# A change to a kernel

A Trainium2 kernel in Tile. Each change is traced through the code before it is run; then its result is given, and at the end why.

## The inputs

From the reference program:

~~~python
D_MODEL = 1024
BATCH = 1
SEQ = 1024
DEPTH = 2
GRID_W = 64
CTX_LEN = 256
MIX_WIDTH = D_MODEL
GROUP_WIDTH = MIX_WIDTH // 4
Q_BLOCK = 128
ROPE_BASE = 10000.0
EPS = 1e-6
MLA_HEADS = 4
MLA_NOPE = 64
MLA_ROPE = 32
MLA_V = GROUP_WIDTH // MLA_HEADS
MLA_Q_RANK = 192
MLA_KV_RANK = 128
GQA_HEADS = 4
GQA_KV_HEADS = 2
GQA_HEAD_DIM = GROUP_WIDTH // GQA_HEADS
SSM_GROUP = 16
SSM_GROUPS = GROUP_WIDTH // SSM_GROUP
SSM_STATE = 64
HY_WIDTH = GROUP_WIDTH
HY_ORDER = 2
HY_EMB = 33
HY_BANDS = (HY_EMB - 1) // 2
HY_HIDDEN = 64
HY_CONV = 3
HY_FAST_DECAY = 0.3
HY_SLOW_DECAY = 1.5
HY_DECAY_TARGET = 1e-2
MLA_COLS = MLA_Q_RANK + MLA_KV_RANK + MLA_ROPE + GROUP_WIDTH
GQA_COLS = (GQA_HEADS + 2 * GQA_KV_HEADS) * GQA_HEAD_DIM + GROUP_WIDTH
SSM_COLS = 2 * GROUP_WIDTH
HY_COLS = (HY_ORDER + 1) * HY_WIDTH + GROUP_WIDTH
IN_COLS = MLA_COLS + GQA_COLS + SSM_COLS + HY_COLS
kernel_name = 'hybrid_parallel_group_dit_block'
~~~

The reference program's inputs, by name, type and shape:

~~~text
x: float32 [1, 1024, 1024]
c: float32 [1, 1024]
ctx: float32 [1, 256, 1024]
c_ctx: float32 [1024]
w_mod: float32 [2, 1024, 3072]
b_mod: float32 [2, 3072]
g_pre: float32 [2, 1024]
g_post: float32 [2, 1024]
w_in: float32 [2, 1024, 2912]
w_out: float32 [2, 1024, 1024]
mla_g_cq: float32 [2, 192]
mla_w_uq: float32 [2, 192, 384]
mla_g_ckv: float32 [2, 128]
mla_w_ukv: float32 [2, 128, 512]
gqa_g_q: float32 [2, 64]
gqa_g_k: float32 [2, 64]
ssm_lambda_re: float32 [2, 2, 16, 64]
ssm_lambda_im: float32 [2, 2, 16, 64]
ssm_log_step: float32 [2, 2, 16]
ssm_b_re: float32 [2, 2, 16, 64, 16]
ssm_b_im: float32 [2, 2, 16, 64, 16]
ssm_c_re: float32 [2, 2, 16, 16, 64]
ssm_c_im: float32 [2, 2, 16, 16, 64]
ssm_d: float32 [2, 256]
ssm_glu_w: float32 [2, 256, 256]
ssm_glu_b: float32 [2, 256]
hy_conv_w: float32 [2, 3, 768]
hy_conv_b: float32 [2, 768]
hy_f_w1: float32 [2, 33, 64]
hy_f_b1: float32 [2, 64]
hy_f_freq1: float32 [2, 64]
hy_f_w2: float32 [2, 64, 64]
hy_f_b2: float32 [2, 64]
hy_f_freq2: float32 [2, 64]
hy_f_w3: float32 [2, 64, 1024]
hy_bias: float32 [2, 2, 256]
~~~

## The kernel

This version passes the check below. Parts that the changes do not touch are left out, as marked.

~~~python
import math
from contextlib import ExitStack
from functools import partial
import numpy as np
import concourse.bass as bass
import concourse.tile as tile
from concourse import mybir
from concourse._compat import with_exitstack
F32 = mybir.dt.float32
F32R = mybir.dt.float32r
I32 = mybir.dt.int32
AF = mybir.ActivationFunctionType
ALU = mybir.AluOpType
AX = mybir.AxisListType
PSUM = bass.MemoryType.PSUM
DRAM = bass.MemoryType.DRAM
ADD, SUB, MUL = ALU.add, ALU.subtract, ALU.mult
MAGIC = 12582912.0
R2 = 0.7071067811865476
EPS = 1e-6
MLA_SCALE = 96.0 ** -0.5
GQA_SCALE = 0.125
def _consts():
    f4 = np.float32
    C = {}
# ... lines 26 to 28 left out
    row = (n // 64).astype(np.float64)
# ... lines 30 to 48 left out
    C["bsel"] = bs
    C["eps"] = np.array([64 * EPS] * 4 + [EPS] * 2 + [96 * EPS, EPS], f4)
    j = np.arange(1024)
    lat = 8 * (j % 128) + j // 128
    j = np.arange(256)
    ctx = 8 * (j % 32) + j // 32
    feats, dec = [], []
    max_decay = math.log(1e-2) / 0.3
    min_decay = math.log(1e-2) / 1.5
    deltas = np.abs(np.linspace(min_decay, max_decay, 256, dtype=f4))
    for nn, order in ((1024, lat), (256, ctx)):
        tt = np.linspace(0.0, 1.0, nn, dtype=f4)[:, None]
        om = (2.0 * math.pi * np.arange(nn, dtype=f4)[:, None] / nn).astype(f4)
        bands = np.linspace(1e-4, 15, 16, dtype=f4)[None, :]
        ph = (bands * om).astype(f4).astype(np.float64)
        z = np.concatenate([tt, np.cos(ph), -np.sin(ph)], -1).astype(f4)
# ... lines 65 to 72 stand in the diff
    ph = ((4 * m + 1) * (8 * c + t)) % 4096
    ang = ph * (np.pi / 2048)
    C["dftf"] = np.ascontiguousarray(np.stack([np.cos(ang), -np.sin(ang)], 1).astype(f4))
    e = np.stack([np.cos(ang), -np.sin(ang)], 0) / 1024.0
    C["dfti"] = np.ascontiguousarray(e.transpose(3, 0, 2, 1).astype(f4))
    m, jj = np.meshgrid(np.arange(256), np.arange(256), indexing="ij")
    ph = ((4 * m + 1) * ctx[jj]) % 1024
    ang = ph * (np.pi / 512)
    full = np.stack([np.cos(ang), -np.sin(ang)], 0)
    f = full.transpose(2, 0, 1).reshape(2, 128, 2, 256)
    C["cdf"] = np.ascontiguousarray(f.transpose(1, 0, 2, 3).astype(f4))
# ... lines 84 to 94 stand in the diff
    L = {}
# ... lines 96 to 102 stand in the diff
    L["g_pre"] = ca(I["g_pre"].reshape(2, 8, 128).transpose(0, 2, 1))
    L["g_post"] = ca(I["g_post"])
    w = I["w_in"].reshape(2, 8, 128, 2912).transpose(0, 2, 1, 3)
    def blocks(colsets):
        return ca(np.stack([w[:, :, :, cs] for cs in colsets], 1))
    ar = np.arange
    hy = 1888
    ss = [1376, 1504]
    ss += [hy + comp * 256 + hf * 128 for hf in range(2) for comp in range(3)]
    ss += [352, 480, 1120, 1248, 1632, 1760, hy + 768, hy + 896]
    L["w_col"] = blocks([ar(s, s + 128) for s in ss])
    def halves(n):
        q = n // 4
        return np.concatenate([ar(0, q), ar(2 * q, 3 * q), ar(q, 2 * q), ar(3 * q, n)])
    h64, h32 = halves(64), halves(32)
# ... lines 118 to 132 left out
    g = np.stack([g, np.roll(g, 32, 1)], 2)
    L["gqk"] = ca(np.concatenate([g, g], 1))
    L["lam_re"] = ca(I["ssm_lambda_re"].transpose(0, 1, 3, 2).reshape(2, 128, 16))
    L["lam_im"] = ca(I["ssm_lambda_im"].transpose(0, 1, 3, 2).reshape(2, 128, 16))
    L["log_step"] = ca(I["ssm_log_step"])
    for nm in ("b_re", "b_im"):
        L[nm] = ca(I["ssm_" + nm].transpose(0, 1, 3, 2, 4).reshape(2, 128, 256))
    for nm in ("c_re", "c_im"):
        L[nm] = ca(I["ssm_" + nm].transpose(0, 1, 4, 2, 3).reshape(2, 128, 256))
    L["ssm_d"] = ca(I["ssm_d"].reshape(2, 2, 128).transpose(0, 2, 1))
    L["glu_w"] = ca(I["ssm_glu_w"].reshape(2, 2, 128, 256).transpose(0, 2, 1, 3))
    L["glu_b"] = ca(I["ssm_glu_b"].reshape(2, 2, 128).transpose(0, 2, 1))
    cw = I["hy_conv_w"].reshape(2, 3, 3, 2, 128)
    L["conv_w"] = ca(cw.transpose(0, 4, 2, 3, 1))
    L["conv_b"] = ca(I["hy_conv_b"].reshape(2, 3, 2, 128).transpose(0, 3, 1, 2))
# ... lines 148 to 155 stand in the diff
    def __init__(self, tc, A, out, dbg):
        self.tc, self.nc, self.A, self.out, self.dbg = tc, tc.nc, A, out, dbg or {}
        self.token = None
    def keep(self, ins):
        if self.token:
            self.tc.stamp_issue_order_token(ins.ins, self.token)
    def load(self, out, in_):
        out, in_ = (x.bitcast(F32) if x.dtype == F32R else x for x in (out, in_))
        self.nc.sync.dma_start(out=out, in_=in_)
    store = load
    def pool(self, name, **k):
        return self.tc.tile_pool(name=name, bufs=1, reuse_waits="tile", **k)
    def a(self, name="a"):
        return self.psx.tile([128, 512], F32, tag="a", name=name, bufs=2)
    def b(self, name="b"):
        return self.psx.tile([128, 512], F32, tag="b", name=name, bufs=2)
    def b2(self, name="b2"):
        return self.ps2.tile([128, 1024], F32, tag="b2", name=name)
    def b1(self, name="b1"):
        return self.ps1.tile([128, 512], F32, tag="b1", name=name)
    def f(self, name="f"):
        return self.psf.tile([128, 512], F32, tag="f", name=name)
    def mm(self, out, lhsT, rhs, start=True, stop=True):
        self.keep(self.nc.tensor.matmul(out, lhsT, rhs, start=start, stop=stop))
# ... lines 180 to 183 left out
    def tt(self, out, a, b, op, eng=None):
        self.keep((eng or self.nc.vector).tensor_tensor(out=out, in0=a, in1=b, op=op))
    def stt(self, out, a, s, b, op0, op1):
        self.keep(self.nc.vector.scalar_tensor_tensor(out=out, in0=a, scalar=s, in1=b, op0=op0, op1=op1))
    def ts(self, out, a, s1, s2=None, op0=MUL, op1=ADD, eng=None):
        eng = eng or self.nc.vector
        if s2 is None:
            self.keep(eng.tensor_scalar(out=out, in0=a, scalar1=s1, scalar2=None, op0=op0))
        else:
            self.keep(eng.tensor_scalar(out=out, in0=a, scalar1=s1, scalar2=s2, op0=op0, op1=op1))
    def act(self, out, in_, func=AF.Identity, **k):
        self.keep(self.nc.scalar.activation(out=out, in_=in_, func=func, **k))
    def lo(self, out_lo, src, hi, eng=None):
        self.tt(out_lo, src, hi.bitcast(F32), SUB, eng)
    def tr(self, out, in_):
        p = in_.shape[0]
        self.keep(self.nc.tensor.transpose(out, in_, self.ident[:p, :p]))
    def setup(self, es):
        tc = self.tc
        self.cp = es.enter_context(tc.tile_pool(name="const", bufs=1))
        self.ps1 = es.enter_context(tc.tile_pool(name="ps1", bufs=2, space=PSUM))
        self.psf = es.enter_context(tc.tile_pool(name="psf", bufs=2, space=PSUM))
        self.dram = es.enter_context(tc.tile_pool(name="dram", bufs=1, space=DRAM))
        cp, nc = self.cp, self.nc
        self.ident = cp.tile([128, 128], F32, name="ident")
        self.load(self.ident, self.A["ident"])
        self.nhalf = cp.tile([128, 16], F32, name="nhalf")
        nc.vector.memset(self.nhalf, -0.5)
        self.ones = cp.tile([128, 2], F32, name="ones")
# ... lines 213 to 238 stand in the diff
        gp = P.tile([128, 8], F32, tag="gpre", name="gpre")
# ... lines 240 to 271 stand in the diff
        A = self.A
        if i < 8:
            self.load(dst, A["x"].rearrange("(c t) d -> t c d", t=8)[i])
        else:
            v = A["ctx"].rearrange("(c t) d -> t c d", t=8)
            for q in range(4):
                self.load(dst[q * 32:(q + 1) * 32, :], v[4 * (i - 8) + q])
    def xn_tile(self, P, xt, xn, junk):
        ss = P.tile([128, 1], F32, tag="ss", name="ss", bufs=3)
        self.act(junk, xt, AF.Square, accum_out=ss)
        rs = P.tile([128, 1], F32, tag="rs", name="rs", bufs=3)
        self.rsqrt(rs, ss, 1, 1.0 / 1024)
        self.ts(xn, xt, rs)
    def norm_cols(self, P, tiles, xns, scl, shf, hh, hl):
        w = 0 if tiles[0] < 8 else 1
        n = 128 * len(tiles)
        c0 = tiles[0] * 128
        for k in range(0, 8, 2):
            ps = self.b1("xps").rearrange("p (k n) -> p k n", k=2)
            h = P.tile([128, 2, n], F32, tag="h32", name="h32", bufs=2)
            for j in range(2):
                for q, xn in enumerate(xns):
                    self.tr(ps[:, j, q * 128:(q + 1) * 128], xn[:, (k + j) * 128:(k + j + 1) * 128])
                a, b = scl[:, k + j, w:w + 1], shf[:, k + j, w:w + 1]
                if j:
                    self.ts(h[:, j], ps[:, j], a, b)
                else:
                    self.act(h[:, j], ps[:, j], AF.Identity, scale=a, bias=b)
# ... lines 300 to 319 stand in the diff
        while c0 < n:
            m = min(step if c0 else 512, n - c0)
            ps = self.f("ipc")
            c = slice(c0, c0 + m)
            for k in range(8):
                self.mm3(ps[:, :m], (hi(k), lo(k)), (self.hh[:, k, c], self.hl[:, k, c]), k == 0, k == 7)
            sink(ps, c0, m)
            c0 += m
    def inproj_raw(self, src, n, dst, P):
        def sink(ps, c0, m):
            o = P.tile([128, 512], F32, tag="ipo", name="ipo", bufs=3)
            self.nc.scalar.copy(o[:, :m], ps[:, :m])
            self.store(dst[:, c0:c0 + m], o[:, :m])
        self.inproj_cols(src, n, sink)
    SUMS = {0: (128, 0, 2, 0), 1: (128, 0, 2, 2), 2: (128, 2, 2, 4), 4: (128, 4, 1, 6), 6: (64, 4, 1, 6), 5: (128, 5, 1, 7)}
    def inproj_qkv(self, l, blk, P):
        late = []
        def sink(ps, c0, m):
# ... lines 338 to 343 left out
            sq = P.tile([128, 512], F32, tag="ipo", name="sq", bufs=3)
# ... lines 345 to 348 left out
            nt = len(late)
            q = ps[:, 384:384 + nt * k].rearrange("p (t k) -> p t k", k=k)
            for i, (sq, t) in enumerate(late):
                self.mm(q[:, i], sq[:r, t * 128:t * 128 + 128], self.bsel[:r, s:s + k], i == 0, i == nt - 1)
            late.clear()
            i1 = (c0 + m) // 128
            dst = self.rs[:, i1 - nt:i1, d:d + k]
            if blk == 6:
                self.tt(dst, q, dst, ADD)
            else:
                self.nc.vector.tensor_copy(dst, q)
        self.inproj_cols(self.A["w_qkv"][l, blk], 1280, sink, 384 if blk in self.SUMS else 512)
    def inproj_gate(self, l, g, n, P):
        def sink(ps, c0, m):
            th = P.tile([128, 512], F32, tag="ipo", name="ipt", bufs=3)
            self.act(th[:, :m], ps[:, :m], AF.Tanh, scale=0.5)
# ... lines 365 to 373 stand in the diff
        c1 = 6.28125
        c2 = 0.0019350051879882812
        c3 = 2 * math.pi - c1 - c2
        for c in (c1, c2, c3):
            self.stt(a, q, -c, a, MUL, ADD)
        pi = 3.1415925
        self.ts(a, a, pi, -pi, ALU.min, ALU.max)
        self.act(h, a, AF.Sin)
        return h
    def half_dft8(self, P, pe, po, dst, sub):
        W = 128
        s = P.tile([128, 3, W], F32, tag="hs", name="hs")
        u = P.tile([128, 2, W], F32, tag="hu", name="hu")
        g = P.tile([128, 3, W], F32, tag="hg", name="hg")
        tt, stt = self.tt, self.stt
        tt(s, pe[0][:, 1:4, :], pe[1][:, 3:0:-1, :], ADD)
        tt(u[:, 0, :], pe[0][:, 0, :], pe[1][:, 0, :], ADD)
        tt(u[:, 1, :], pe[0][:, 0, :], pe[1][:, 0, :], SUB)
        tt(g[:, 0, :], s[:, 0, :], s[:, 2, :], ADD)
        tt(g[:, 1, :], s[:, 0, :], s[:, 2, :], SUB)
        tt(g[:, 2, :], u[:, 0, :], s[:, 1, :], ADD)
        tt(s[:, 1, :], u[:, 0, :], s[:, 1, :], SUB)
        tt(dst[:, 0, :], g[:, 2, :], g[:, 0, :], ADD)
        tt(dst[:, 4, :], g[:, 2, :], g[:, 0, :], SUB)
        stt(s[:, 0, :], g[:, 1, :], R2, u[:, 1, :], MUL, ADD)
        stt(s[:, 2, :], g[:, 1, :], -R2, u[:, 1, :], MUL, ADD)
        d = P.tile([128, 3, W], F32, tag="hd", name="hd")
        f = P.tile([128, 2, W], F32, tag="hu", name="hf")[:, 0]
        O = P.tile([128, 3, W], F32, tag="hg", name="hO")
        tt(d, po[0][:, 1:4, :], po[1][:, 3:0:-1, :], SUB)
        tt(O[:, 1, :], d[:, 0, :], d[:, 2, :], SUB)
        tt(f, d[:, 0, :], d[:, 2, :], ADD)
        stt(O[:, 0, :], f, R2, d[:, 1, :], MUL, ADD)
        stt(O[:, 2, :], f, R2, d[:, 1, :], MUL, SUB)
# ... lines 408 to 534 stand in the diff
        s = P.tile([128, 2, 4, W], F32, tag="ds", name="ds")
        d = P.tile([128, 2, 4, W], F32, tag="dd", name="dd")
        tt(d, x[:, :, 0:4], x[:, :, 4:8], SUB, pool)
        tt(s, x[:, :, 0:4], x[:, :, 4:8], ADD)
        yield
        o = out.rearrange("p r t w -> p (r t) w")
        def pair(i, j):
# ... lines 542 to 546 left out
        tt(v, d[:, :, 0], d[:, ::-1, 2], SUB, pool)
        tt(pr, d[:, :, 1], d[:, :, 3], ADD, pool)
        tt(qt, d[:, :, 1], d[:, :, 3], SUB, pool)
# ... lines 550 to 565 left out
    def cmul(self, P, a, b, tags, shape, bufs=1):
# ... lines 567 to 576 left out
        self.act(out, x, AF.Identity, scale=cw[:, 1:2], bias=cb)
# ... lines 578 to 597 left out
    def long_conv(self, P, src, kd, last, sink):
        nc = self.nc
        kt = P.tile([128, 2, 8, 128], F32, tag="lk", name="lk")
        self.load(kt, kd)
        X = P.tile([128, 2, 8, 128], F32, tag="lX", name="lX")
        for part in range(2):
            for h in range(2):
                pd = self.a("ldft").rearrange("p (t c) -> p t c", t=4)
# ... lines 606 to 627 left out
    def hyena(self, l, P, hyD, kD, sc):
        nc = self.nc
        cw, cb = self.hy_taps(l, P, sc)
        self.ff = P.tile([128, 2, 8, 128], F32, name="hff")
# ... lines 632 to 634 left out
        for hf in range(2):
# ... lines 636 to 660 left out
    def hyena_ctx(self, l, P, hyD, kC, sc):
        nc = self.nc
        cw, cb = self.hy_taps(l, P, sc)
        cdf = P.tile([128, 2, 2, 256], F32, name="hcdf")
# ... lines 665 to 684 left out
        src = toks[0]
        for o in range(2):
            kt = P.tile([128, 2, 2, 256], F32, tag="hck", name="hck")
# ... lines 688 to 699 left out
            if o == 0:
                ps = self.b("hco").rearrange("p (a c) -> p a c", a=2)
                for a in range(2):
                    for i in range(4):
                        mt, ri = divmod(i, 2)
# ... lines 705 to 707 left out
                src = z
                yield
            else:
                for hf in range(2):
                    ps = self.b("hco")
                    for i in range(4):
                        mt, ri = divmod(i, 2)
# ... lines 715 to 718 left out
    def ssm_poles(self, l, P, Q):
        nc, A = self.nc, self.A
# ... lines 721 to 724 left out
        tt, ts, stt = self.tt, self.ts, self.stt
# ... lines 726 to 755 left out
        q, th, x, s, cm = t16(), t16(), t16(), t16(), t16()
# ... lines 757 to 788 left out
        mr = t16()
# ... lines 790 to 815 left out
        def cm_b(o, a, b, n, eng=None):
# ... lines 817 to 840 left out
        b0 = P.tile([128, 2, 16, 16], F32, name="b0")
        cw = Q.tile([128, 2, 16, 16], F32, name="cw")
        for ri, nm in enumerate(("re", "im")):
# ... lines 844 to 857 left out
        nc, tt = self.nc, self.tt
# ... lines 859 to 873 left out
        def at(i, m=1):
# ... lines 875 to 890 left out
    def ssm_tables(self, l, P, poles):
        nc, A = self.nc, self.A
        tt, ts, stt = self.tt, self.ts, self.stt
# ... lines 894 to 898 left out
        cp = P.tile([128, 2, 16, 32], F32, name="cpad")
# ... lines 900 to 905 left out
        G = 4
# ... lines 907 to 958 left out
        pad = P.tile([128, 352], F32, tag="sw0", name="pad")
# ... lines 960 to 970 left out
    def ssm(self, l, P, uD, yD, tabs, ctx):
        nc = self.nc
        tt = self.tt
        tD, eD, fD, mD, rho = tabs
        G = 2
        lo, hi = (0, 160) if ctx else (32, 160)
# ... lines 977 to 985 left out
        V, R = states(), readout(0)
# ... lines 987 to 995 left out
        def drive(gc):
# ... lines 997 to 1001 left out
            D = P.tile([128, 2, G, 192], F32, tag="sD", name="sD", bufs=2)
# ... lines 1003 to 1008 left out
        def scan(gc, V, tb, D):
            self.cmul(P, (D[:, 0], D[:, 1]), (tb[:, 0], tb[:, 1]), ("scm0", "scm1"), [128, G, 192], 2)
            nc.gpsimd.memset(V[0:64, :, :, 0:1], 0.0)
            nc.gpsimd.memset(V[64:128, :, :, 191:192], 0.0)
            for g in range(G):
                rb = rho[:, gc * G + g:gc * G + g + 1]
                for ri in range(2):
                    nc.vector.tensor_tensor_scan(V[0:64, ri, g, 1:192], rb[0:64].to_broadcast([64, 191]),
                                                 D[0:64, ri, g, 0:191], initial=0.0, op0=MUL, op1=ADD)
                    nc.vector.tensor_tensor_scan(V[64:128, ri, g, 190::-1], rb[64:128].to_broadcast([64, 191]),
                                                 D[64:128, ri, g, 191:0:-1], initial=0.0, op0=MUL, op1=ADD)
            c0 = P.tile([128, G, 192], F32, tag="scm0", name="sb0", bufs=2)
            c1 = P.tile([128, G, 192], F32, tag="scm1", name="sb1", bufs=2)
            tt(c0, V[:, 0], tb[:, 1], MUL, nc.gpsimd)
            tt(c1, V[:, 1], tb[:, 1], MUL, nc.gpsimd)
            tt(V[:, 0], V[:, 0], tb[:, 0], MUL)
            tt(V[:, 1], V[:, 1], tb[:, 0], MUL)
            tt(V[:, 0], V[:, 0], c1, ADD)
            tt(V[:, 1], V[:, 1], c0, SUB)
            if ctx:
                nc.gpsimd.tensor_copy(V[64:128, :, :, 0:32], V[64:128, :, :, 160:192])
# ... lines 1030 to 1059 left out
        nc, A = self.nc, self.A
# ... lines 1061 to 1068 left out
        for c0 in range(0, N, 256):
# ... lines 1070 to 1095 left out
    def split(self, P, ps, tag, bufs=3):
        r, n = ps.shape
        t = P.tile([128, 2, 256], F32R, tag=tag, name="sp", bufs=bufs)[:r, :, :n]
# ... lines 1099 to 1103 left out
        t = P.tile([128, 4, 128], F32R, tag="pv", name="pv", bufs=2).rearrange("p (m h) d -> p m h d", m=m)
# ... lines 1105 to 1110 left out
        hi = W.tile(shape, F32R, name=name + "h")
        lo = W.tile(shape, F32R, name=name + "l")
        raw = W.tile([128, shape[1]], F32, tag="pv", name="swr", bufs=2)
# ... lines 1114 to 1117 left out
    def prep(self, l, W, nq):
        nc, A = self.nc, self.A
# ... lines 1120 to 1134 left out
        raw = W.tile([128, 512], F32, tag="pv", name="swr", bufs=2)
# ... lines 1136 to 1143 left out
        for c0, n in self.CHUNKS:
# ... lines 1145 to 1156 left out
                y = W.tile([128, 3, 256], F32, tag="py", name="py")
# ... lines 1158 to 1165 left out
            def rotate(p):
                gi = p // 2
                R = temp()
# ... lines 1169 to 1198 left out
            R = rotate(2)
# ... lines 1200 to 1227 left out
            if need_q:
# ... lines 1229 to 1233 left out
                R = pr[0]
# ... lines 1235 to 1242 left out
    def attention(self, l, P, W, nq, side):
# ... lines 1244 to 1251 left out
        for kind, p in pairs:
# ... lines 1253 to 1277 left out
        def load_q(x):
# ... lines 1279 to 1282 left out
            if h == 0:
                c = slice(x["q"] * 256, x["q"] * 256 + 256)
                q = pr["q"] = W.tile([128, 2, 2, 256], F32R, tag="aq", name="aq", bufs=3)
                src = (self.gP if pr["kind"] == "g" else self.mQ)[p, :, :, c].rearrange("(h d) s n -> s d h n", h=2)
                self.load(q[0:64, 0], src[0])
                self.load(q[64:128, 0], src[1])
                if pr["kind"] == "m":
                    src = self.mS[p * 64:p * 64 + 64, :, c].rearrange("(h d) s n -> s d h n", h=2)
# ... lines 1291 to 1315 left out
        def scale(t, x, qi):
# ... lines 1317 to 1325 left out
        def exp(qi, x):
            m = x["m"]
            pt = W.tile([128, 1280], F32, tag="aP", name="aP", bufs=4)
# ... lines 1329 to 1333 left out
        def tr(c, x):
            ps = self.f("apt").rearrange("p (k q) -> p k q", k=2)
            for k in range(2):
                for qi in range(2):
                    j = 2 * c + k
                    self.tr(ps[:, k, qi * 128:qi * 128 + 128], x["pt"][qi][:, j * 128:j * 128 + 128])
            hi = W.tile([128, 2, 256], F32R, tag="aPh", name="aPh", bufs=3)
            lo = W.tile([128, 2, 256], F32R, tag="aPl", name="aPl", bufs=3)
            x["P"][c] = (ps, hi, lo)
        def hi(c, x):
            ps, h, _ = x["P"][c]
            self.keep(nc.scalar.copy(h, ps))
        def lo(c, x):
            ps, h, l_ = x["P"][c]
            self.lo(l_, ps, h)
# ... lines 1349 to 1397 left out
        for s in self.ORDER.split():
            nm, off = (s[:-2], int(s[-2:])) if s[-2:-1] in ("+", "-") else (s, 0)
# ... lines 1400 to 1413 left out
    def out_weights(self, l, P, R):
        wh = P.tile([128, 8, 1024], F32R, name="owh")
        wl = P.tile([128, 8, 1024], F32R, name="owl")
        for k in range(8):
            for h in (slice(0, 512), slice(512, 1024)):
                raw = R.tile([128, 512], F32, tag="owr", name="owr", bufs=2)
# ... lines 1420 to 1424 left out
    def outproj(self, l, P, i, w, gt, getx, putx):
# ... lines 1426 to 1439 left out
        ps = self.b2("ops")
        for k in range(8):
            st, sp = k == 0, k == 7
# ... lines 1443 to 1446 left out
        xt = P.tile([128, 1024], F32, tag="oxt", name="oxt")
        getx(xt, i)
        y = P.tile([128, 1024], F32, tag="oy", name="oy", bufs=4)
        ss = P.tile([128, 1], F32, tag="oss", name="oss", bufs=2)
        self.act(y, ps, AF.Square, accum_out=ss)
# ... lines 1452 to 1457 left out
def weave(*gens):
    out = [None] * len(gens)
    live = dict(enumerate(gens))
    while live:
        for i, g in list(live.items()):
            try:
                next(g)
            except StopIteration as e:
                out[i] = e.value
                del live[i]
    return out
@with_exitstack
def dit_kernel(ctx: ExitStack, tc: tile.TileContext, A, out, dbg=None):
# ... lines 1471 to 1476 left out
    for l in range(2):
        need = l == 0
        n = 1280 if need else 1024
        k.mixD = k.dram.tile([128, 8, 1280], F32, name=f"mixD{l}")
        k.gD = k.dram.tile([128, 8, 1280], F32, name=f"gD{l}")
        k.qkvD = k.dram.tile([128, 7, 1280], F32, name=f"qkvD{l}")
        uD = k.dram.tile([128, 2, 1280], F32, name=f"uD{l}")
        yD = k.dram.tile([128, 2, 1280], F32, name=f"yD{l}")
        hyD = k.dram.tile([128, 6, 1280], F32, name=f"hyD{l}")
        if l == 0:
            hp = ExitStack()
            H = hp.enter_context(k.pool("hp"))
            k.hh = H.tile([128, 8, 1280], F32R, name="hh")
            k.hl = H.tile([128, 8, 1280], F32R, name="hl")
        ws = ExitStack()
        k.wp = ws.enter_context(k.pool("wp", side="right"))
# ... lines 1493 to 1543 stand in the diff
        wo = ExitStack()
        k.ps2 = wo.enter_context(tc.tile_pool(name="ps2", bufs=2, space=PSUM))
        def side(R):
            O = wo.enter_context(k.pool("wo", side="right"))
            yield from k.out_weights(l, O, R)
        with k.pool("att") as W, k.pool("ast") as P:
            k.attention(l, P, W, n, side(W))
        w = k.wo
        if l == 0:
            hp = ExitStack()
            H = hp.enter_context(k.pool("hp"))
            k.hh = H.tile([128, 8, 1280], F32R, name="hh")
            k.hl = H.tile([128, 8, 1280], F32R, name="hl")
        with k.pool("op") as P:
            def getx(t, i):
                if l == 0:
                    k.load_x(t, i)
                else:
                    k.load(t, xD[:, i])
# ... lines 1563 to 1569 stand in the diff
                if i == tiles[-1]:
                    wo.close()
                if l == 0:
                    k.xn_tile(P, y, y, ps)
                    xns.append(y)
                    if len(xns) == 2:
                        k.norm_cols(P, (i - 1, i), xns, scl, shf, k.hh, k.hl)
                        xns = []
        if dbg and f"mix{l}" in dbg:
            k.store(dbg[f"mix{l}"].rearrange("a p n -> p a n")[:, :, :n], k.mixD[:, :, :n])
            k.store(dbg[f"gate{l}"].rearrange("a p n -> p a n")[:, :, :n], k.gD[:, :, :n])
        if dbg and "x1" in dbg and l == 0:
            k.store(dbg["x1"].rearrange("i p n -> p i n"), xD)
_OUTS = [((1, 1024, 1024), "float32")]
def kernel(**inputs):
# ... lines 1585 to 1588 left out
    feeds, A = {}, {}
# ... lines 1590 to 1592 left out
        A[name] = nc.dram_tensor(f"in_{name}_dram", a.shape, mybir.dt.from_np(a.dtype), kind="ExternalInput").ap()
    shape, dtype = _OUTS[0]
# ... lines 1595 to 1599 left out
~~~

## The check

Each version is built for the chip and then run in the instruction-level simulator with its race detector on. The run must end, and the outputs must be finite and agree with the reference within bounds. A version can fail by a data race, a semaphore race, a deadlock, NaN or inf, wrong values, a read of memory that it has not written, or a refusal by the build. The simulator fills memory that was never written with NaN and refuses most reads of bytes that still belong to an earlier tile. Tile gives a tile its slot at its first write; tiles of one tag take their slots in the order in which the code first writes them, while other ready work may be reordered; a deadlock over slots is found when the kernel is built.

## Change 1, to the kernel above

~~~diff
--- before.py
+++ after.py
@@ -65,8 +65,8 @@
         feats.append(z[order].T)
         dec.append(np.exp((-tt * deltas[None, :]).astype(np.float64)).astype(f4)[order])
     z = np.concatenate(feats, 1)
-    C["zlat"] = np.ascontiguousarray(np.concatenate([z[:, :512], z[:, 512:1024]], 0))
-    C["zctx"] = np.ascontiguousarray(np.pad(z[:, 1024:], ((0, 33), (0, 0))))
+    C["z"] = np.concatenate([np.concatenate([z[:, i * 512:i * 512 + 512], z[:, 1024 + i * 128:1152 + i * 128]], 1)
+                             for i in range(2)], 0)
     d = np.concatenate(dec, 0).reshape(10, 128, 2, 128)
     C["decay"] = np.ascontiguousarray(d.transpose(1, 2, 0, 3))
     c, t, m = np.meshgrid(np.arange(128), np.arange(8), np.arange(128), indexing="ij")
@@ -84,11 +84,7 @@
     g = (full / 256.0).reshape(2, 2, 128, 256)
     C["cdi"] = np.ascontiguousarray(g.transpose(2, 1, 0, 3).astype(f4))
     C["pad"] = np.ascontiguousarray(np.pad(np.eye(128, dtype=f4), ((0, 0), (112, 112))))
-    sel = np.zeros((3, 256), f4)
-    sel[0, :128] = 1
-    sel[1, 128:] = 1
-    sel[2, :] = 1
-    C["sel"] = sel
+    C["sel"] = np.array([[1, 0], [0, 1], [1, 0], [0, 1], [1, 1]], f4)
     return C
 def _layout(I):
     ca = np.ascontiguousarray
@@ -96,7 +92,7 @@
     L["x"] = ca(I["x"][0])
     L["ctx"] = ca(I["ctx"][0])
     L["cc"] = ca(np.stack([I["c"][0], I["c_ctx"]], 0).reshape(2, 8, 128).transpose(2, 1, 0))
-    wm = I["w_mod"].reshape(2, 8, 128, 24, 128)
+    wm = I["w_mod"].reshape(2, 8, 128, 6, 512)
     L["w_mod"] = ca(wm.transpose(0, 3, 2, 1, 4))
     L["b_modT"] = ca(I["b_mod"].reshape(2, 24, 128).transpose(0, 2, 1)[:, :, :16])
     L["b_modg"] = ca(I["b_mod"][:, None, 2048:])
@@ -148,8 +144,7 @@
     L["f_w1"] = ca(I["hy_f_w1"])
     L["f_w2"] = ca(I["hy_f_w2"])
     L["f_w3"] = ca(I["hy_f_w3"])
-    for nm in ("b1", "freq1", "b2", "freq2"):
-        L["f_" + nm] = ca(I["hy_f_" + nm][:, :, None])
+    L["f_par"] = ca(np.tile(np.stack([I["hy_f_" + nm] for nm in ("b1", "b2", "freq1", "freq2")], 2), (1, 2, 1)))
     L["hy_bias"] = ca(I["hy_bias"].reshape(2, 2, 2, 128).transpose(0, 3, 1, 2))
     return L
 class K:
@@ -213,26 +208,30 @@
         nc.vector.memset(self.ones, 1.0)
         self.bsel = cp.tile([128, 6], F32, name="bsel")
         self.load(self.bsel, self.A["bsel"])
+        self.sel = cp.tile([5, 2], F32, name="sel")
+        self.load(self.sel, self.A["sel"])
     def rsqrt(self, out, ss, n, scale):
         self.ts(out, ss, scale, EPS)
         self.tt(out, out, self.nhalf[:, :n], ALU.pow, self.nc.gpsimd)
-    def mod_blocks(self, l, P, blocks):
-        cc = P.tile([128, 8, 2], F32, tag="cc", name="cc")
+    def mod_setup(self, P):
+        cc = P.tile([128, 8, 2], F32, name="cc")
         self.load(cc, self.A["cc"])
-        sc = P.tile([128, 8, 2], F32, tag="csl", name="csl")
+        sc = P.tile([128, 8, 2], F32, name="csl")
         self.act(sc, cc, AF.Tanh, scale=0.5)
         self.stt(sc, sc, 1.0, cc, ADD, MUL)
         self.ts(sc, sc, 0.5)
-        for blk in blocks:
-            ps = self.f("mps")
-            for h in range(2):
-                w = self.wtile(("hi", "lo")[h], F32)
-                self.load(w, self.A["w_mod"][l, blk, :, h * 4:h * 4 + 4])
-                for k in range(4):
-                    self.mm(ps[:2, :128], sc[:, h * 4 + k, :], w[:, k, :], h + k == 0, h == 1 and k == 3)
-            ms = P.tile([2, 128], F32, tag="msb", name="msb")
-            self.nc.scalar.copy(ms, ps[:2, :128])
-            yield blk, ms
+        self.sp = self.cp.tile([128, 8, 4], F32R, name="csp")
+        self.nc.scalar.copy(self.sp[:, :, 0:2], sc)
+        self.lo(self.sp[:, :, 2:4], sc, self.sp[:, :, 0:2])
+    def mod_block(self, l, P, blk):
+        ps = self.f("mps")
+        for k in range(8):
+            hi, lo = self.wload(self.A["w_mod"][l, blk, :, k], [128, 512], P, 5, (self.nc.vector, self.nc.gpsimd)[k % 2])
+            self.mm(ps[:4], self.sp[:, k], hi, k == 0, False)
+            self.mm(ps[:2], self.sp[:, k, 0:2], lo, False, k == 7)
+        ms = P.tile([4, 512], F32, tag="msb", name="msb")
+        self.nc.scalar.copy(ms, ps[:4])
+        return ms
     def modulation(self, l, P):
         scl = self.cp.tile([128, 8, 2], F32, tag="scl", name="scl", bufs=2)
         shf = self.cp.tile([128, 8, 2], F32, tag="shf", name="shf", bufs=2)
@@ -240,32 +239,33 @@
         self.load(gp, self.A["g_pre"][l])
         bt = P.tile([128, 16], F32, tag="bmt", name="bmt")
         self.load(bt, self.A["b_modT"][l])
-        for blk, ms in self.mod_blocks(l, P, range(16)):
-            pt = self.f("mpt")
-            self.tr(pt[:, :2], ms)
-            k = blk % 8
-            dst = (shf if blk < 8 else scl)[:, k, :]
-            self.tt(dst, pt[:, :2], bt[:, blk:blk + 1].to_broadcast([128, 2]), ADD)
-            if blk >= 8:
-                self.ts(dst, dst, 1.0, gp[:, k:k + 1], ADD, MUL)
+        for blk in range(4):
+            ms = self.mod_block(l, P, blk)
+            pt = self.f("mpt")[:, :8].rearrange("p (k n) -> p k n", k=4)
+            for k in range(4):
+                self.mm(pt[:, k], ms[:, k * 128:(k + 1) * 128], self.sel[0:4, 0:2], k == 0, k == 3)
+            k = blk % 2 * 4
+            dst = (shf if blk < 2 else scl)[:, k:k + 4, :]
+            self.tt(dst, pt, bt[:, blk * 4:blk * 4 + 4].unsqueeze(2).to_broadcast([128, 4, 2]), ADD)
+            if blk >= 2:
+                self.stt(dst, dst, 1.0, gp[:, k:k + 4].unsqueeze(2).to_broadcast([128, 4, 2]), ADD, MUL)
         return scl, shf
     def mod_gates(self, l, P):
-        gD = self.dram.tile([2, 1024], F32, name=f"modg{l}")
-        for blk, ms in self.mod_blocks(l, P, range(16, 24)):
-            self.store(gD[:, (blk - 16) * 128:(blk - 15) * 128], ms)
+        gD = self.dram.tile([4, 1024], F32, name=f"modg{l}")
+        for blk in range(2):
+            self.store(gD[:, blk * 512:(blk + 1) * 512], self.mod_block(l, P, 4 + blk))
         return gD
     def gate_rows(self, l, which, P, gD):
         A = self.A
-        mg = P.tile([3, 1024], F32, tag="oy", name="mg", bufs=4)
-        self.load(mg[0:2, :], gD)
-        self.load(mg[2:3, :], A["b_modg"][l])
-        sel = P.tile([3, 128], F32, tag="sel", name="sel")
-        self.load(sel, A["sel"][:, which * 128:(which + 1) * 128])
+        mg = P.tile([5, 1024], F32, tag="oy", name="mg", bufs=4)
+        self.load(mg[0:4, :], gD)
+        self.load(mg[4:5, :], A["b_modg"][l])
         g = P.tile([128, 1024], F32, tag="gt", name="gt", bufs=2)
         self.load(g, A["g_post"][l].partition_broadcast(128))
         ps = self.b2("gps")
         for h in range(2):
-            self.mm(ps[:, h * 512:(h + 1) * 512], sel, mg[:, h * 512:(h + 1) * 512])
+            self.mm(ps[:, h * 512:(h + 1) * 512], self.sel[:, which:which + 1].to_broadcast([5, 128]),
+                    mg[:, h * 512:(h + 1) * 512])
         self.tt(g, ps, g, MUL)
         return g
     def load_x(self, dst, i):
@@ -300,20 +300,16 @@
             hi = hh[:, k:k + 2, c0:c0 + n]
             self.nc.vector.tensor_copy(hi, h)
             self.lo(hl[:, k:k + 2, c0:c0 + n], h, hi, self.nc.gpsimd)
-    def wtile(self, kind, dt, bufs=4):
-        return self.wp.tile([128, 4, 128], dt, tag="w" + kind, name="w" + kind, bufs=bufs)
+    def wload(self, src, shape, P, bufs, eng):
+        raw = P.tile(shape, F32, tag="wraw", name="wraw", bufs=bufs)
+        hi, lo = (self.wp.tile(shape, F32R, tag="w" + t, name="w" + t, bufs=4) for t in ("hi", "lo"))
+        self.load(raw, src)
+        self.nc.scalar.copy(hi, raw)
+        self.lo(lo, raw, hi, eng)
+        return hi, lo
     def wblock(self, src):
-        hi, lo = [], []
-        for h in range(2):
-            a = self.wtile("hi", F32R)
-            b = self.wtile("lo", F32R)
-            raw = self.wtile("raw", F32, 2)
-            self.load(raw, src[:, h * 4:h * 4 + 4, :])
-            self.nc.scalar.copy(a, raw)
-            self.lo(b, raw, a, self.nc.gpsimd)
-            hi.append(a)
-            lo.append(b)
-        return (lambda k: hi[k // 4][:, k % 4, :]), (lambda k: lo[k // 4][:, k % 4, :])
+        w = [self.wload(src[:, h * 4:h * 4 + 4, :], [128, 4, 128], self.wp, 2, self.nc.gpsimd) for h in range(2)]
+        return tuple(lambda k, i=i: w[k // 4][i][:, k % 4, :] for i in (0, 1))
     def inproj_cols(self, src, n, sink, step=512):
         hi, lo = self.wblock(src)
         c0 = 0
@@ -365,9 +361,10 @@
             self.stt(th[:, :m], th[:, :m], 1.0, ps[:, :m], ADD, MUL)
             self.store(self.gD[:, g, c0:c0 + m], th[:, :m])
         self.inproj_cols(self.A["w_col"][l, 8 + g], n, sink)
-    def sin_layer(self, P, ps, fr, fb, n, h):
+    def sin_layer(self, P, pss, fr, fb, n, h):
         a = P.tile([128, n], F32, tag="fpp", name="fa")
-        self.act(a, ps, AF.Identity, scale=fr, bias=fb)
+        for c, ps in pss:
+            self.act(a[:, c], ps, AF.Identity, scale=fr, bias=fb)
         q = P.tile([128, n], F32, tag="hfilt", name="fq", bufs=2)
         self.ts(q, a, 1.0 / (2 * math.pi), MAGIC, MUL, ADD)
         self.ts(q, q, -MAGIC, None, ADD)
@@ -408,127 +405,131 @@
         a, b = (SUB, ADD) if sub else (ADD, SUB)
         tt(dst[:, 1:4, :], s, O, a)
         tt(dst[:, 7:4:-1, :], s, O, b)
-    def filters(self, l, P, kind):
+    def filters(self, l, P, ctx):
         nc, A = self.nc, self.A
-        lat = kind == "lat"
-        i0, nt, halves = (0, 8, 2) if lat else (8, 2, 1)
-        nz = nt * 128 // halves
+        nz = 640 if ctx else 512
+        zz = P.tile([66, nz], F32, tag="hfilt", name="zz", bufs=2)
+        self.load(zz, A["z"][:, :nz])
         w1 = P.tile([66, 128], F32, name="fw1")
         w2 = P.tile([128, 128], F32, name="fw2")
         w3 = P.tile([128, 1024], F32, name="fw3")
         nc.vector.memset(w1, 0.0)
         nc.vector.memset(w2, 0.0)
         par = P.tile([128, 4], F32, name="fpar")
+        self.load(par, A["f_par"][l])
         for th in range(2):
             q = slice(th * 64, th * 64 + 64)
             self.load(w1[th * 33:th * 33 + 33, q], A["f_w1"][l])
             self.load(w2[q, q], A["f_w2"][l])
-            self.load(w3[q, :], A["f_w3"][l])
-            for i, nm in enumerate(("b1", "freq1", "b2", "freq2")):
-                self.load(par[q, i:i + 1], A["f_" + nm][l])
         fb = P.tile([128, 2], F32, name="fb")
-        self.tt(fb[:, 0:1], par[:, 0:1], par[:, 1:2], MUL)
-        self.tt(fb[:, 1:2], par[:, 2:3], par[:, 3:4], MUL)
-        zz = P.tile([66, nz], F32, tag="hfilt", name="zz", bufs=2)
-        self.load(zz, A["z" + kind])
+        self.tt(fb, par[:, 0:2], par[:, 2:4], MUL)
+        for th in range(2):
+            self.load(w3[th * 64:th * 64 + 64, :], A["f_w3"][l])
         bias = P.tile([128, 4], F32, name="hbias")
         self.load(bias, A["hy_bias"][l].rearrange("p o h -> p (o h)"))
-        if lat:
-            ff = P.tile([128, 2, 8, 128], F32, tag="fdft", name="fff")
-            self.load(ff, A["dftf"])
-        else:
-            cdf = P.tile([128, 2, 2, 256], F32, tag="fdft", name="fcdf")
-            self.load(cdf, A["cdf"])
-        h = None
-        for i, (w, src) in enumerate(((w1, zz), (w2, None))):
-            src = src if src is not None else h
-            ps = self.a("fps")[:, :nz]
-            self.mm(ps, w, src)
+        ff = P.tile([128, 2, 8, 128], F32, tag="fdft", name="fff")
+        self.load(ff, A["dftf"])
+        h = zz
+        for i, w in enumerate((w1, w2)):
+            pss = []
+            for c in (slice(0, 512), slice(512, nz))[:1 + ctx]:
+                ps = self.a("fps")[:, :c.stop - c.start]
+                self.mm(ps, w, h[:, c])
+                pss.append((c, ps))
             h = P.tile([128, nz], F32, tag=("kt", "fh")[i], name="fh")
-            self.sin_layer(P, ps, par[:, 2 * i + 1:2 * i + 2], fb[:, i:i + 1], nz, h)
+            self.sin_layer(P, pss, par[:, 2 + i:3 + i], fb[:, i:i + 1], nz, h)
             yield
         w3v = w3.rearrange("p (o d x c) -> p o d x c", o=2, d=2, x=2)
-        if lat:
-            kD = self.dram.tile([128, 2, 2, 2, 8, 128], F32, name=f"kD{l}")
-        else:
-            kD = self.dram.tile([128, 2, 2, 2, 256], F32, name=f"kC{l}")
-        sc = self.cp.tile([128, 4], F32, tag="fs" + kind, name="fs", bufs=2)
-        dec = [None, None]
-        def build(hf, o):
-            if o == 0:
-                dec[hf] = P.tile([128, nt, 128], F32, tag="fdec", name="fdec")
-                self.load(dec[hf], A["decay"][:, hf, i0:i0 + nt])
-            hfl = P.tile([128, nt, 2, 128], F32, tag="hfilt", name="hfilt", bufs=2)
-            acc = P.tile([128, 512], F32, tag="hacc", name="hacc")
-            for q in range(0, nt, 2):
-                ps = self.a("hps").rearrange("p (k d c) -> p k d c", k=2, d=2)
-                for k in range(2):
-                    th, c0 = divmod((q + k) * 128, nz)
-                    r = slice(th * 64, th * 64 + 64)
-                    self.mm(ps[:, k], h[r, c0:c0 + 128], w3v[r, o, :, hf, :])
-                self.tt(hfl[:, q:q + 2], ps, dec[hf][:, q:q + 2, :].unsqueeze(2).to_broadcast([128, 2, 2, 128]), MUL)
-                flat = hfl[:, q:q + 2].rearrange("p k d c -> p (k d c)")
-                if q == 0:
-                    self.act(acc, flat, AF.Square)
-                else:
-                    sq = P.tile([128, 512], F32, tag="fsb", name="hsq")
-                    self.act(sq, flat, AF.Square)
-                    self.tt(acc, acc, sq, ADD, nc.gpsimd)
-            pp = P.tile([128, nt, 128], F32, tag="fpp", name="fpp")
-            f0, b0 = hfl[:, :, 0, :], hfl[:, :, 1, :]
-            self.tt(pp, f0, b0, ADD)
-            nc.vector.tensor_copy(pp[0:1, 0, :], hfl[0:1, 0, 0, :])
-            nc.vector.memset(hfl[0:1, 0, 1, :], 0.0)
-            self.tt(f0, f0, b0, SUB)
-            ps = self.a("sps")
-            for x in range(4):
-                self.mm(ps[:, 0:1], acc[:, x * 128:x * 128 + 128], self.ones[:, 0:1], x == 0, x == 3)
-            j = o * 2 + hf
-            so = sc[:, j:j + 1]
-            t4 = P.tile([128, 2], F32, tag="ht4", name="ht4")
-            self.ts(t4[:, 0:1], ps[:, 0:1], 1.0, EPS)
-            self.tt(so, t4[:, 0:1], self.nhalf[:, :1], ALU.pow, nc.gpsimd)
-            self.tt(t4[:, 1:2], t4[:, 0:1], so, MUL)
-            self.tt(t4[:, 1:2], t4[:, 1:2], bias[:, j:j + 1], MUL)
-            br = self.a("brow")
-            self.mm(br[0:1, 0:128], t4[:, 1:2], self.ident)
-            self.tt(pp[0:1, 0, :], pp[0:1, 0, :], br[0:1, :128], ADD)
-            return pp, f0
-        def transform(hf, o, pq):
-            for ri, src in enumerate(pq):
-                kt = P.tile([128, nt, 128], F32, tag="kt", name="kt")
-                if lat:
-                    ab = []
-                    for part in range(2):
-                        pd = []
-                        for h in range(2):
-                            pd.append((self.a, self.b)[h]("fdft").rearrange("p (t c) -> p t c", t=4))
-                            for t in range(4):
-                                self.mm(pd[h][:, t, :], ff[:, part, h * 4 + t, :], src[:, h * 4 + t, :])
-                        sb = P.tile([128, 4, 128], F32, tag="fsb", name="fsb")
-                        nc.scalar.copy(sb, pd[1])
-                        ab.append((pd[0], sb))
-                    self.half_dft8(P, ab[ri], ab[1 - ri], kt, ri == 1)
-                    self.store(kD[:, hf, o, ri], kt)
+        out = []
+        for kind in range(1 + ctx):
+            i0, nt = ((0, 8), (8, 2))[kind]
+            if kind:
+                cdf = P.tile([128, 2, 2, 256], F32, tag="fdft", name="fcdf")
+                self.load(cdf, A["cdf"])
+            kD = self.dram.tile([128, 2, 2, 2, 256] if kind else [128, 2, 2, 2, 8, 128], F32, name=f"k{kind}{l}")
+            sc = self.cp.tile([128, 4], F32, tag=f"fs{kind}", name="fs", bufs=2)
+            out += [kD, sc]
+            dec = [None, None]
+            def build(hf, o):
+                if o == 0:
+                    dec[hf] = P.tile([128, nt, 128], F32, tag="fdec", name="fdec")
+                    self.load(dec[hf], A["decay"][:, hf, i0:i0 + nt])
+                hfl = P.tile([128, nt, 2, 128], F32, tag="hfilt", name="hfilt", bufs=2)
+                acc = P.tile([128, 512], F32, tag="hacc", name="hacc")
+                for q in range(0, nt, 2):
+                    for ks in ((0,), (1,)) if kind else ((0, 1),):
+                        ps = self.a("hps").rearrange("p (k d c) -> p k d c", k=2, d=2)[:, :len(ks)]
+                        for x, k in enumerate(ks):
+                            th, c0 = (k, 512) if kind else divmod((q + k) * 128, 512)
+                            r = slice(th * 64, th * 64 + 64)
+                            self.mm(ps[:, x], h[r, c0:c0 + 128], w3v[r, o, :, hf, :])
+                        e = slice(q + ks[0], q + ks[-1] + 1)
+                        self.tt(hfl[:, e], ps, dec[hf][:, e, :].unsqueeze(2).to_broadcast([128, len(ks), 2, 128]), MUL)
+                    flat = hfl[:, q:q + 2].rearrange("p k d c -> p (k d c)")
+                    if q == 0:
+                        self.act(acc, flat, AF.Square)
+                    else:
+                        sq = P.tile([128, 512], F32, tag="fsb", name="hsq")
+                        self.act(sq, flat, AF.Square)
+                        self.tt(acc, acc, sq, ADD, nc.gpsimd)
+                ps = self.a("sps")
+                for x in range(4):
+                    self.mm(ps[:, 0:1], acc[:, x * 128:x * 128 + 128], self.ones[:, 0:1], x == 0, x == 3)
+                j = o * 2 + hf
+                so = sc[:, j:j + 1]
+                t4 = P.tile([128, 2], F32, tag="ht4", name="ht4")
+                self.ts(t4[:, 0:1], ps[:, 0:1], 1.0, EPS)
+                self.tt(so, t4[:, 0:1], self.nhalf[:, :1], ALU.pow, nc.gpsimd)
+                self.tt(t4[:, 1:2], t4[:, 0:1], so, MUL)
+                self.tt(t4[:, 1:2], t4[:, 1:2], bias[:, j:j + 1], MUL)
+                yield
+                pp = P.tile([128, nt, 128], F32, tag="fpp", name="fpp")
+                f0, b0 = hfl[:, :, 0, :], hfl[:, :, 1, :]
+                self.tt(pp, f0, b0, ADD)
+                nc.vector.tensor_copy(pp[0:1, 0, :], hfl[0:1, 0, 0, :])
+                nc.vector.memset(hfl[0:1, 0, 1, :], 0.0)
+                self.tt(f0, f0, b0, SUB)
+                br = self.a("brow")
+                self.mm(br[0:1, 0:128], t4[:, 1:2], self.ident)
+                self.tt(pp[0:1, 0, :], pp[0:1, 0, :], br[0:1, :128], ADD)
+                yield pp, f0
+            def transform(hf, o, pq):
+                for ri, src in enumerate(pq):
+                    kt = P.tile([128, nt, 128], F32, tag="kt", name="kt")
+                    if kind == 0:
+                        ab = []
+                        for part in range(2):
+                            pd = []
+                            for h in range(2):
+                                pd.append((self.a, self.b)[h]("fdft").rearrange("p (t c) -> p t c", t=4))
+                                for t in range(4):
+                                    self.mm(pd[h][:, t, :], ff[:, part, h * 4 + t, :], src[:, h * 4 + t, :])
+                            sb = P.tile([128, 4, 128], F32, tag="fsb", name="fsb")
+                            nc.scalar.copy(sb, pd[1])
+                            ab.append((pd[0], sb))
+                        self.half_dft8(P, ab[ri], ab[1 - ri], kt, ri == 1)
+                        self.store(kD[:, hf, o, ri], kt)
+                        yield
+                    else:
+                        ps = self.a("cdft")
+                        pv = ps[:, :256].rearrange("p (m c) -> p m c", m=2)
+                        for mt in range(2):
+                            for a in range(2):
+                                self.mm(pv[:, mt, :], cdf[:, a, ri, mt * 128:mt * 128 + 128], src[:, a, :], a == 0, a == 1)
+                        nc.scalar.copy(kt, pv)
+                        self.store(kD[:, o, ri, :, hf * 128:hf * 128 + 128], kt)
+            prev = None
+            for hf in range(2):
+                for o in range(2):
+                    b = build(hf, o)
+                    next(b)
                     yield
-                else:
-                    ps = self.a("cdft")
-                    pv = ps[:, :256].rearrange("p (m c) -> p m c", m=2)
-                    for mt in range(2):
-                        for a in range(2):
-                            self.mm(pv[:, mt, :], cdf[:, a, ri, mt * 128:mt * 128 + 128], src[:, a, :], a == 0, a == 1)
-                    nc.scalar.copy(kt, pv)
-                    self.store(kD[:, o, ri, :, hf * 128:hf * 128 + 128], kt)
-        prev = None
-        for hf in range(2):
-            for o in range(2):
-                pq = build(hf, o)
-                yield
-                if prev:
-                    yield from transform(*prev)
-                prev = (hf, o, pq)
-        yield from transform(*prev)
-        return kD, sc
+                    if prev:
+                        yield from transform(*prev)
+                    prev = (hf, o, next(b))
+                    yield
+            yield from transform(*prev)
+        return out
     def dft8(self, P, x, out):
         W = 128
         tt, stt, pool = self.tt, self.stt, self.nc.gpsimd
@@ -1493,51 +1494,62 @@
         px = ExitStack()
         k.psx = px.enter_context(tc.tile_pool(name="psx", bufs=1, space=PSUM))
         with k.pool("fil", side="right") as F, k.pool("pol") as Q:
-            fil = k.filters(l, F, "lat")
+            fil = k.filters(l, F, need)
             next(fil)
-            with k.pool("polt") as P:
-                with tc.high_priority(20000):
-                    poles = k.ssm_poles(l, P, Q)
-                if l == 0:
-                    with k.pool("np") as P:
-                        scl, shf = k.modulation(0, P)
-                        for g0 in range(0, 10, 2):
-                            xns = []
-                            for i in (g0, g0 + 1):
-                                xt = P.tile([128, 1024], F32, tag="xt", name="xt", bufs=2)
-                                k.load_x(xt, i)
-                                xn = P.tile([128, 1024], F32, tag="xn", name="xn", bufs=4)
-                                k.xn_tile(P, xt, xn, xn)
-                                xns.append(xn)
-                            k.norm_cols(P, (g0, g0 + 1), xns, scl, shf, k.hh, k.hl)
+            mr = ExitStack()
+            if l == 0:
+                M = mr.enter_context(k.pool("mod"))
+            with k.pool("polt") as P, tc.high_priority(20000):
+                poles = k.ssm_poles(l, P, Q)
+            if l == 0:
+                with tc.high_priority(20000), k.pool("np") as P:
+                    k.mod_setup(M)
+                    scl, shf = k.modulation(0, M)
+                    for g0 in range(0, 10, 2):
+                        xns = []
+                        for i in (g0, g0 + 1):
+                            xt = P.tile([128, 1024], F32, tag="xt", name="xt", bufs=2)
+                            k.load_x(xt, i)
+                            xn = P.tile([128, 1024], F32, tag="xn", name="xn", bufs=3)
+                            k.xn_tile(P, xt, xn, xn)
+                            xns.append(xn)
+                        k.norm_cols(P, (g0, g0 + 1), xns, scl, shf, k.hh, k.hl)
+                    mods = [k.mod_gates(x, M) for x in range(2)]
+                    scl, shf = k.modulation(1, M)
+            mr.close()
             with k.pool("tab") as P:
-                (kD, scl_l), tabs = weave(fil, k.ssm_tables(l, P, poles))
-            if need:
-                (kC, scl_c), = weave(k.filters(l, F, "ctx"))
+                kf, tabs = weave(fil, k.ssm_tables(l, P, poles))
         k.rs = k.cp.tile([128, 10, 8], F32, tag="rs", name="rs")
+        def inproj_u():
+            for x in range(2):
+                k.inproj_raw(A["w_col"][l, x], 1280, uD[:, x], k.wp)
+        def scan():
+            with k.pool("ssm") as Q:
+                weave(k.ssm(l, Q, uD, yD, tabs, need))
+        if need:
+            inproj_u()
         for x in range(7):
             k.inproj_qkv(l, x, k.wp)
         for x in range(6):
             k.inproj_raw(A["w_col"][l, 2 + x], n, hyD[:, x], k.wp)
-        for x in range(2):
-            k.inproj_raw(A["w_col"][l, x], 1280, uD[:, x], k.wp)
+        if not need:
+            inproj_u()
         with tc.high_priority(20000):
             with k.pool("hyp", side="right") as P:
-                weave(k.hyena(l, P, hyD, kD, scl_l))
+                weave(k.hyena(l, P, hyD, *kf[:2]))
+                if need:
+                    scan()
                 with k.pool("pre") as Q:
                     k.prep(l, Q, n)
-                with k.pool("ssm") as Q:
-                    weave(k.ssm(l, Q, uD, yD, tabs, need))
+                if not need:
+                    scan()
                 with k.pool("ssf") as R:
                     weave(k.ssm_finish(l, R, uD, yD, need))
                     if need:
                         with k.pool("hyc") as Q:
-                            weave(k.hyena_ctx(l, Q, hyD, kC, scl_c))
+                            weave(k.hyena_ctx(l, Q, hyD, *kf[2:]))
         for g in range(8):
             k.inproj_gate(l, g, n, k.wp)
-        mod = k.mod_gates(l, k.wp)
-        if l == 0:
-            scl, shf = k.modulation(1, k.wp)
         px.close()
         ws.close()
         hp.close()
@@ -1563,7 +1575,7 @@
             def putx(t, i):
                 k.store(xD[:, i] if l == 0 else ot[i], t)
             tiles = range(10 if need else 8)
-            gt = [k.gate_rows(l, x, P, mod) for x in range(2 if need else 1)]
+            gt = [k.gate_rows(l, x, P, mods[l]) for x in range(2 if need else 1)]
             xns = []
             for i in tiles:
                 y, ps = k.outproj(l, P, i, w, gt[i // 8], getx, putx)
~~~

### Trace

1. Hunks in order.
- `C["z"]` becomes [66, 640]; `C["sel"]` becomes [5, 2].
- `w_mod` is laid out [2, 6, 128, 8, 512]; `f_par` is [2, 128, 4], columns b1, b2, freq1, freq2.
- `setup` loads `self.sel` into `cp`.
- `mod_setup` writes `self.sp` [128, 8, 4] F32R; `mod_block` runs F32R matmuls into `ps[:4]` and `ps[:2]` of tag "f".
- `modulation`: 4 blocks, `pt` [128, 4, 2]; `mod_gates`: `gD` [4, 1024]; `gate_rows`: `mg` of 5 rows, broadcast `lhsT`.
- `wload`: tag "wraw" in the caller's pool, "whi"/"wlo" in `wp`.
- `sin_layer` and `filters`: one generator for both kinds, `nz` 640; `build` split in two; tags "hfilt", "fpp", "kt", "fh", "fdft", "fdec", "a".
- Main: pool "mod", `xn` bufs 4 to 3, modulation of both layers moved early, `inproj_u` and `scan` reordered.

2. Constants. `z` rows 0:33 hold latent columns 0:512 plus context 0:128; rows 33:66 hold 512:1024 plus context 128:256. In `build`, kind 0, q=6, k=1: `divmod(896, 512)` = (1, 384). Kind 1: `(k, 512)` gives rows `k*64`, columns 512:640, context tile k. `par[:, 2 + i]` is the frequency and `fb = par[:, 0:2] * par[:, 2:4]` pairs b1 with freq1, b2 with freq2. These match.

3. `mod_block` values. Weight column index is blk*512 + c; `A["w_mod"][l, blk, :, k]` is [128, 512]. Rows 0:2 receive hi·hi + hi·lo, rows 2:4 receive lo·hi. Only k=0's first matmul has start. The Trainium skill, "PSUM — Partial Sum Buffer", states that such a matmul clears the bits of the bank on the written quadrant and any matmul write sets them per quadrant and column, so the `ps[:2]` writes accumulate. `stop` falls on `ps[:2]` only; the same page gives the last flag no observable effect. All four rows are written before `copy(ms, ps[:4])`. `self.lo` writes an F32R output as in `wload`, on VectorE or GpSimd with SBUF operands only.

4. `modulation`. `pt[:, k] = ms[:, 128k:128k+128].T @ sel[0:4]`: column 0 sums rows 0 and 2, column 1 rows 1 and 3. Start on k=0 clears the bank; k=1..3 write columns 2:8 with clear bits and overwrite. blk 0,1 give `shf` 0:4, 4:8 with `bt` 0:8; blk 2,3 give `scl` with `bt` 8:16. `gate_rows`: `sel[:, which]` is [1,0,1,0,1] or [0,1,0,1,1], adding the bias row 4. Whether a step-0 stationary operand is legal the Trainium skill does not say; this stays open as a smaller risk.

5. Can "scl"/"shf" deadlock? bufs=2, two allocations: `modulation(0, M)` and `modulation(1, M)`. Rebinding `scl, shf` comes after the layer-0 `norm_cols`, and the `outproj` loop of layer 0 needs layer 1's values. `mods` persists to l=1. No wait on a third slot arises.

6. "whi"/"wlo", bufs=4, in `mod_block`: each pair is read only by its two matmuls, k=0..7 rotate. "wraw" has 5 slots in M. "f", 2 slots: `mps` then `mpt`, `ms` (one slot) is read by the `pt` matmuls before the next `copy`. Each release precedes the write that needs it. `xn` with 3 slots: group g0=0 holds two, `xn` 2 takes the third, `xn` 3 waits for `norm_cols` of group 0, which depends only on `scl`, `shf`.

7. Filter slots, kind 0. "hfilt" (2 slots): `zz`, `fq`, `fq`, then `hfl`00, 01, 10, 11. Code order: build00 part 1, part 2; build01 part 1; transform00; build01 part 2; build10 part 1. `hfl`10 needs `hfl`00's slot, freed by transform00 (ri=1 reads `f0`), which needs nothing later. "fpp" (1 slot): `pp`01 is written after transform00 reads `pp`00. "kt": the first `h` is released by the `w2` matmuls; "fh" lives through both kinds with no second tile. No cycle.

8. Kind 1. `cdf` on "fdft" waits for `ff`, released by the last kind-0 transform, earlier in code. `fdec` waits for kind-0 builds. The closures read `kind`, `nt`, `kD` while their own iteration is still running, because `yield from transform(*prev)` ends it. `h` inside `transform` is local, so `build` still sees the filter `h`. `out` = [kD, sc, kC, sc], matching `kf[:2]` and `kf[2:]`.

9. Row tiles in one bank? Kind 1 gives rows 0:64 and 64:128 separate "a" tiles. Kind 0 pairs (q, q+1): q=2 gives 256, 384, both th=0; q=4 gives 512, 640, both th=1. Each tile has a single row group. `pss` holds two "a" tiles with bufs=2, both read by `sin_layer` before the next.

10. Pool lifetimes. Before, `np` was nested inside `polt`; now M opens, `polt` opens and closes, `np` opens and closes, M closes: properly nested. `mod_setup` writes `self.sp` before the first `mod_block`, in `cp`, so it outlives M.

11. Space per partition at the "mod" stage: `hh`+`hl` 80 KiB; `wp` whi 8, wlo 8, wraw 4, ipo 6 = 26 KiB; F: hfilt 16, fw3 4, fdft 8, fpp 4, kt 4, fh 2.5, fdec 4, hacc 2, fsb 2, fw1/fw2 1, DFT temporaries 5.5 = about 53 KiB, up 0.5; M: wraw 10, msb 2 = about 12.5 KiB; `np`: xt 8, xn 12, h32 4 = 24 KiB. Sum about 196 KiB plus `cp` and Q. The old version held `np` at 28 KiB together with `polt`; now `polt` and `np` are not open together, and M adds 12.5 while `xn` gives back 4. The sizes of `polt` and Q are left out, so the total cannot be formed. In `tab`, M is closed and F is almost unchanged.

12. Reordering. For l=0 `inproj_u` writes `uD` before `scan` reads it; `prep` follows `scan` in code, and `ssm_finish` follows both. `tabs` is built by `ssm_tables` under the `tab` pool as before; its stores are in lines left out. PSUM pools remain ps1 2, psf 2, psx 4 banks.

13. Weighing. No fault follows from the printed lines. The riskiest new access is the shared bank `pt`, where four outputs carry one start flag; `k == 0` on the first matmul and disjoint columns close it. Open risks are a build refusal of the broadcast `lhsT`, of the 2- and 4-column F32R matmuls, or of space in the "mod" stage. The forecast is a pass.

Verdict before the run: it passes the check (chance of passing: 66 in 100).

### Result

The version passed the check.

## Why change 1 passed

A near version failed with a data race:

~~~text
PsumBankConflict: PSUM bank conflict (core 0): PE WRITE(hps_2592) and the earlier PE WRITE(hps_2592) both use PSUM bank 4, partitions 0-31, and nothing orders them: the earlier instruction is PE instruction #961 and engine PE is only synchronized with PE instructions through #953. PSUM collision: two Tensor Engine matmuls from different row tiles (stationary operands at SBUF partitions 0 and 64, tiling mode 64x128) write the same PSUM bank quadrant (partitions 0-127 and 0-127) without ordering. The PE array runs different row tiles of one tiling mode concurrently; on trn2 this is NRT error 1004 (PSUM_COLLISION) at 4 or more fp32 columns per matmul and silently wrong sums at 1-2 columns.
[cut]
~~~

From that version to this one:

~~~diff
--- before.py
+++ after.py
@@ -458,10 +458,12 @@
                 acc = P.tile([128, 512], F32, tag="hacc", name="hacc")
                 for q in range(0, nt, 2):
-                    ps = self.a("hps").rearrange("p (k d c) -> p k d c", k=2, d=2)
-                    for k in range(2):
-                        th, c0 = (k, 512) if kind else divmod((q + k) * 128, 512)
-                        r = slice(th * 64, th * 64 + 64)
-                        self.mm(ps[:, k], h[r, c0:c0 + 128], w3v[r, o, :, hf, :])
-                    self.tt(hfl[:, q:q + 2], ps, dec[hf][:, q:q + 2, :].unsqueeze(2).to_broadcast([128, 2, 2, 128]), MUL)
+                    for ks in ((0,), (1,)) if kind else ((0, 1),):
+                        ps = self.a("hps").rearrange("p (k d c) -> p k d c", k=2, d=2)[:, :len(ks)]
+                        for x, k in enumerate(ks):
+                            th, c0 = (k, 512) if kind else divmod((q + k) * 128, 512)
+                            r = slice(th * 64, th * 64 + 64)
+                            self.mm(ps[:, x], h[r, c0:c0 + 128], w3v[r, o, :, hf, :])
+                        e = slice(q + ks[0], q + ks[-1] + 1)
+                        self.tt(hfl[:, e], ps, dec[hf][:, e, :].unsqueeze(2).to_broadcast([128, len(ks), 2, 128]), MUL)
                     flat = hfl[:, q:q + 2].rearrange("p k d c -> p (k d c)")
                     if q == 0:
~~~

The weakest point is the `hps` matmul in `build` for the context filters. Before the change the context pass had `nz` 256, so `divmod((q + k) * 128, nz)` gave `th` 0 for both tiles and both stationary operands started at partition 0. The change moves context tile 1 to partitions 64:128 of `h`, by `th, c0 = (k, 512) if kind`.

The near version wrote `ps[:, 0]` and `ps[:, 1]` of one "a" tile, a single bank, from `h[0:64]` and `h[64:128]`. The message names this: two writes of `hps_2592`, bank 4, stationary operands at partitions 0 and 64. The pair is the context one, since the latent pairs (0,1), (2,3), (4,5), (6,7) have `th` 0, 0, 1, 1.

The rule is in the message and in the Trainium skill, "PSUM — Partial Sum Buffer": different row tiles may not write one bank × quadrant at once, even at disjoint columns. The two agree, including error 1004 from 4 fp32 columns; each matmul here writes 256.

`for ks in ((0,), (1,)) if kind else ((0, 1),):` closes it: `self.a("hps")` is called once per `ks`, so each row tile has its own tile and live tiles do not share a bank. A chip run: not run.

The trace in hindsight. Step 9 decided it: separate "a" tiles for rows 0:64 and 64:128, one row group per latent pair. Step 13 ranked `pt` as riskiest rather than `hps`, where the near version failed. Step 11's "up 0.5" holds for F: `fh` grows from 2 to 2.5 KiB, while `fw1`, `fw2`, `fw3` held one slot each before as well, because both calls of `filters` for l=0 gave their tiles the same names and so shared the slots. Step 6's "read only by its two matmuls" is not exact: `wload` also reads `hi` in `self.lo`, which comes earlier in code and adds no cycle. Steps 11 and 12 rested on left-out lines (`polt`, Q, the stores of `tabs`). The result settles the open doubts for build and simulator only: the broadcast `lhsT`, the 2- and 4-column F32R matmuls and the space in "mod" were accepted.

To carry over. When a change moves a matmul's operands to another start partition (0 to 64 here), list the start partition of every matmul that writes the same PSUM tile. Different row tiles of one tiling mode must not write one bank × quadrant without an ordering, even at disjoint columns; separate banks avoid it.
